# A change to a kernel

A Trainium2 kernel in raw Bass. Each change is traced through the code before it is run; then its result is given, and at the end why.

## The inputs

From the reference program:

~~~python
D_MODEL = 1024
BATCH = 1
SEQ = 256
DEPTH = 1
N_META = 16
EPS = 1e-6
SB_HEADS = 8
SB_HEAD_DIM = D_MODEL // 16
SB_WIDTH = SB_HEADS * SB_HEAD_DIM
SB_BLOCK = 128
GLA_HEADS = 4
GLA_DV = D_MODEL // 8
GLA_DK = GLA_DV // 2
GLA_WIDTH = GLA_HEADS * GLA_DV
GLA_KW = GLA_HEADS * GLA_DK
GLA_GATE_RANK = 16
GLA_TAU = 16.0
GLA_CHUNK = 64
MIX_WIDTH = SB_WIDTH + GLA_WIDTH
IN_SPLITS = [SB_WIDTH, SB_WIDTH, SB_WIDTH, GLA_KW, GLA_KW, GLA_WIDTH, GLA_WIDTH, GLA_GATE_RANK]
IN_COLS = sum(IN_SPLITS)
PEER_HEADS = 8
PEER_NKEYS = 128
PEER_TOPK = 16
PEER_QDIM = 128
PEER_HALF = PEER_QDIM // 2
N_EXPERTS = PEER_NKEYS * PEER_NKEYS
PEER_BLOCK = 256
N_HEADS = 8
HEAD_DIM = 128
ATTN_WIDTH = N_HEADS * HEAD_DIM
N_IDX_HEADS = 8
IDX_DIM = 64
TOPK_MAX = 256
CONV_WIDTH = D_MODEL
CONV_K = 3
D_FF = ((8 * D_MODEL // 3 + 255) // 256) * 256
Q_BLOCK = 128
IDX_SCALE = (N_IDX_HEADS ** -0.5) * (IDX_DIM ** -0.5)
PROJ_WIDTH = int(sum(_PROJ_SIZES))
_drawn_inputs = setup_inputs
def setup_inputs(seed=0):
    out = dict(first_inputs(seed))
    for name, value in second_inputs(seed + 1).items():
        if name != "x":
            out[name + "_2"] = value
    return out
def setup_inputs(seed=0):
    import zlib
    import numpy as np
    out = dict(_drawn_inputs(seed))
    spreads = {}
    factors = {'norm_ffn_g_2': 4.068, 'norm_final_g_2': 2.824}
    for name, (base, spread) in spreads.items():
        noise = np.random.default_rng([zlib.crc32(name.encode()), seed]).standard_normal(out[name].shape)
        drawn = base * np.exp(spread * noise) if base else spread * noise
        out[name] = __import__('jax').numpy.asarray(drawn.astype(out[name].dtype))
    for name, factor in factors.items():
        out[name] = (out[name] * factor).astype(out[name].dtype)
    return out
~~~

## The kernel

This version passes the check below. Parts that the changes do not touch are left out, as marked.

~~~python
import math
from contextlib import ExitStack
import numpy as np
import concourse.bass as bass
from concourse import mybir
F32 = mybir.dt.float32
F32R = mybir.dt.float32r
BF16 = mybir.dt.bfloat16
U32 = mybir.dt.uint32
ALU = mybir.AluOpType
ACT = mybir.ActivationFunctionType
AX = mybir.AxisListType
P = 128
D = 1024
C = D // P
META = 16
REAL = 256
T = META + REAL
EPS = 1e-6
SB_HEADS, SB_DIM = 8, 64
GLA_HEADS, GLA_DK, GLA_DV = 4, 64, 128
# ... lines 22 to 26 left out
PH, NKEYS, TOPK = 8, 128, 16
CHAINS = 2 * PH
# ... lines 29 to 43 left out
BLOCK = 1024
RING = 4
# ... lines 46 to 56 left out
FIRST, COUNT, BLOCKS = stages()
SMALL = {}
# ... lines 59 to 62 left out
    SMALL[_name] = (_at, _n)
    _at += _n
SMALL_COLS = _at
KEYS_COLS = PH * NKEYS
KIWI_COLS = C * (2 * IDX_DIM + IDX_HEADS)
TILE0 = {}
# ... lines 69 to 72 left out
    TILE0[_name] = _at
# ... lines 74 to 82 left out
VALUE_AT = [512, 768, 0, 256]
# ... lines 84 to 87 left out
def build(nc, stream, rows_dram, small_dram, keys_dram, kiwi_dram, gain_dram, x_dram, gain_rows_dram, meta_2_dram, out_dram):
    with ExitStack() as ctx:
        def sb(name, shape, dt=F32):
            return ctx.enter_context(nc.sbuf_tensor(name, shape, dt))
        def sem(name):
            return ctx.enter_context(nc.semaphore(name))
        ps = ctx.enter_context(nc.psum_tensor("ps", [P, 8, 512], F32))
        work = sb("work", [P, WORK])
        ring = sb("ring", [P, RING, BLOCK])
        res = sb("res", [P, C, T])
        w_hi = sb("w_hi", [P, RING, BLOCK], F32R)
# ... lines 99 to 102 left out
        peer_root = sb("peer_root", [P, 2])
        small = sb("small", [P, SMALL_COLS])
        ones = sb("ones", [P, P])
        eps = sb("eps", [P, 1])
# ... lines 107 to 115 left out
        var, rstd = spare[:, 0:T], spare[:, T:2 * T]
        def tokens_of(x, n):
            return x[:, 0:C * n].rearrange("p (c t) -> p c t", c=C)
# ... lines 119 to 148 left out
        vtok = one["vtok"].rearrange("p (k n) -> p k n", k=3)
        kbd = one["kbd"].rearrange("p (n t) -> p n t", n=4)
        zm = one["zm"].rearrange("p (h n) -> p h n", h=9)
# ... lines 152 to 174 left out
        sq1 = one["sq"]
# ... lines 176 to 187 left out
        peer_x = (tokens_of(x_peer, REAL), tokens_of(x_lo, REAL))
# ... lines 189 to 216 left out
        landed = [sem(f"landed{i}") for i in range(RING)]
        block_begun, w_hi_ready, w_lo_ready = sem("block_begun"), sem("w_hi_ready"), sem("w_lo_ready")
        x_hi_ready, x_lo_ready = sem("x_hi_ready"), sem("x_lo_ready")
        keys_landed, kiwi_landed = sem("keys_landed"), sem("kiwi_landed")
        x_landed = [sem(f"x_landed{i}") for i in range(4)]
        small_landed, stored = sem("small_landed"), sem("stored")
        zeroed, consts = sem("zeroed"), sem("consts")
        vec_step, act_step, pool_step = sem("vec_step"), sem("act_step"), sem("pool_step")
        tile_ready = sem("tile_ready")
        tile_taken = [sem(f"tile_taken{i}") for i in range(BANKS)]
        squares_ready, folded, sum_ready, root_ready, normed = (
            sem(n) for n in ("squares_ready", "folded", "sum_ready", "root_ready", "normed"))
        glr_ready, glr_taken, gate_logits_ready, gate_biased, gate_soft = (
            sem(n) for n in ("glr_ready", "glr_taken", "gate_logits_ready", "gate_biased",
                             "gate_soft"))
        kbd_ready, z0_ready, z_ready, z_taken, soft_ready, sp_ready, s_ready, d_ready, a_ready = (
            sem(n) for n in ("kbd_ready", "z0_ready", "z_ready", "z_taken", "soft_ready", "sp_ready",
                             "s_ready", "d_ready", "a_ready"))
        vbd_ready, sb_out_ready, sb_mixed, pe_used_sp = (
            sem(n) for n in ("vbd_ready", "sb_out_ready", "sb_mixed", "pe_used_sp"))
        z0_taken, q_zeroed = sem("z0_taken"), sem("q_zeroed")
        k_wide, wide_ready, wide_taken, mix_hi, mix_lo = (
            sem(n) for n in ("k_wide", "wide_ready", "wide_taken", "mix_hi", "mix_lo"))
        head_sq, head_sum, head_logged, head_rooted = (
            sem(n) for n in ("head_sq", "head_sum", "head_logged", "head_rooted"))
        q_exp_in, q_exp, q_decayed, k_exp, k_decayed, k_used = (
            sem(n) for n in ("q_exp_in", "q_exp", "q_decayed", "k_exp", "k_decayed", "k_used"))
        gla_masked, gla_out_ready, silu_ready, gla_mixed = (
            sem(n) for n in ("gla_masked", "gla_out_ready", "silu_ready", "gla_mixed"))
        residual, meta_values_ready = sem("residual"), sem("meta_values_ready")
        key_scores_ready, key_scores_taken, tops_shifted, tops_exp, experts_chosen, gates_ready = (
            sem(n) for n in ("key_scores_ready", "key_scores_taken", "tops_shifted", "tops_exp",
                             "experts_chosen", "gates_ready"))
        row_landed = [sem(f"row_landed{i}") for i in range(ROWS)]
        row_used, dotted, diag_ready, x_turned = (
            sem(n) for n in ("row_used", "dotted", "diag_ready", "x_turned"))
        gains_landed = sem("gains_landed")
        tok_scaled, tok_rooted, tok_kept, tok_normed, tok_turned, kept_turned, tok_squared = (
# ... lines 255 to 262 stand in the diff
        logits_ready, masked_ready, probs_ready, probs_scaled, probs_turned, turned_taken = (
            sem(n) for n in ("logits_ready", "masked_ready", "probs_ready", "probs_scaled",
                             "probs_turned", "turned_taken"))
        attn_ready, attn_taken, conv_ready, sigmoid_ready, conv_gated, mixed_ready = (
            sem(n) for n in ("attn_ready", "attn_taken", "conv_ready", "sigmoid_ready", "conv_gated",
                             "mixed_ready"))
        vis_ready = sem("vis_ready")
        gain_landed, down_ready, final_step, final_rooted, out_ready = (
            sem(n) for n in ("gain_landed", "down_ready", "final_step", "final_rooted", "out_ready"))
# ... lines 272 to 274 left out
        def split_hi(act, b, turn=None):
            if b >= BLOCKS:
                return
            t, k = (0, b % RING) if turn is None else (turn, b % RING)
            act.wait_ge(landed[k], t * 16 + 16 * (b // RING + 1))
            if turn is not None or b >= RING:
                act.wait_ge(block_begun, t * RING + (b - RING + 2))
            nc.scalar.activation(w_hi[:, k, :], ring[:, k, :], ACT.Copy).then_inc(w_hi_ready, 1)
        def split_lo(dve, b, turn=None):
            if b >= BLOCKS:
                return
            t, k = (0, b % RING) if turn is None else (turn, b % RING)
            dve.wait_ge(w_hi_ready, t * RING + (b + 1))
            nc.vector.tensor_tensor(w_lo[:, k, :], ring[:, k, :], w_hi[:, k, :].bitcast(F32),
                                    ALU.subtract).then_inc(w_lo_ready, 1)
        def operand_hi(act, n, src, ready, value, each=1, halves=(0, 1)):
            tokens = src.shape[2]
            for half in halves:
# ... lines 293 to 295 left out
                nc.scalar.activation(x_parts[tokens][0][:, c, :], src[:, c, :], ACT.Copy).then_inc(x_hi_ready, 1)
# ... lines 297 to 309 left out
        def tile_is_taken(eng, g):
            eng.wait_ge(tile_taken[BANK[g]], ORD[g] + 1)
        def tiles_are_taken(eng, g):
            for bank in range(BANKS):
                if BEFORE[g][bank]:
                    eng.wait_ge(tile_taken[bank], BEFORE[g][bank])
# ... lines 316 to 321 left out
        def _(sp):
            for piece in range(4):
                sp.dma_start(res[:, 2 * piece:2 * piece + 2, :].rearrange("p c t -> p (c t)"),
                             x_dram[:, 2 * T * piece:2 * T * (piece + 1)]).then_inc(x_landed[piece], 16)
            sp.dma_start(small[:, :], small_dram).then_inc(small_landed, 16)
# ... lines 327 to 403 left out
        def _(pe):
# ... lines 405 to 411 left out
            def column_block(b, g, tokens, turn=0, tile_turn=None, owed=False, operand=None, skip=0, parts=None, low_first=False):
# ... lines 413 to 420 left out
                for n, (c, part) in enumerate(products):
# ... lines 422 to 426 left out
                    if n == 0 or n == 1 and owed:
                        last.then_inc(block_begun, 1)
                    if low_first and n == C - 1:
                        last.then_inc(mix_lo_read, 1)
                last.then_inc(tile_ready, 1)
            def columns(name, tokens, operand, owed=False):
                b0, g0, n = FIRST[name], TILE0[name], COUNT[name]
# ... lines 434 to 442 left out
            def value_blocks(name, between=None):
# ... lines 444 to 447 left out
                for n in range(COUNT[name] // 2):
# ... lines 449 to 451 left out
                    for j in range(3):
# ... lines 453 to 455 left out
                        for c in range(C):
                            hi = w_hi[:, k:k + 2, c * P:(c + 1) * P]
                            lo = w_lo[:, k:k + 2, c * P:(c + 1) * P]
                            if j == 0:
                                i = mm(out[0:PAIR], x_meta[:, c, :, :], hi, start=c == 0, stop=False)
                                if c == 0:
                                    i.then_inc(block_begun, 1)
                                last = mm(out[0:PAIR], x_meta[:, c, :, :], lo, start=False, stop=c == C - 1)
                                if c == 0 and n:
                                    last.then_inc(block_begun, 1)
# ... lines 466 to 524 left out
            def suffix_sums(h):
                pe.wait_ge(sp_ready, h + 1)
                if h < 8:
# ... lines 528 to 533 left out
                    mm(ps[:, 7, P:2 * P], ones[:, 0:P], s[:, 2 * P:W], start=False, stop=True,
                       skip_group_check=True).then_inc(s_ready, 1)
# ... lines 536 to 542 left out
            def meta_values(half):
# ... lines 544 to 548 left out
                cols = slice(256 * half, 256 * half + 256)
                mm(ps[:, 5, cols], one["rep"][0:PAIR, :], vtok[0:PAIR, 0, cols], start=True,
                   stop=True).then_inc(meta_values_ready, 1)
            def gla_values():
                tiles_are_taken(pe, TILE0["w_in_values"] + 6)
                pe.wait_ge(gla_masked, 4)
                for h in range(GLA_HEADS):
                    o = ps[:, 2 + h // 2, 256 * (h % 2):256 * (h % 2) + 256]
                    cols = slice(512 + GLA_DV * h, 512 + GLA_DV * h + GLA_DV)
                    mm(o, vtok[:, 1, cols], A[:, h, 0:2 * P], start=True, stop=False)
                    mm(o[:, P:2 * P], vtok[:, 2, cols], A[:, h, 2 * P:W], start=False, stop=False)
                    last = mm(o, vtok[0:PAIR, 0, cols], A0[0:PAIR, h, :], start=False, stop=True)
                last.then_inc(gla_out_ready, 1)
            def gla_sums():
                pe.wait_ge(d_ready, 9)
                pe.wait_ge(head_sq, 1)
                for j in range(2):
                    last = mm(ps[:, 6 + j, :], ones[:, 0:P], sqh[:, 512 * j:512 * j + 512], start=True, stop=True)
                last.then_inc(head_sum, 1)
            def sb_values(half):
                if half:
                    tiles_are_taken(pe, TILE0["w_out"])
                else:
                    tiles_are_taken(pe, TILE0["w_in_values"] + 9)
                    pe.wait_ge(a_ready, 9)
                pe.wait_ge(vbd_ready, half + 1)
# ... lines 575 to 581 stand in the diff
            def sb_sums(half):
                pe.wait_ge(head_logged, 1)
                pe.wait_ge(head_sq, half + 2)
                mm(ps[:, 6 + half, :], one["blk64"], sqh[:, 512 * half:512 * half + 512], start=True,
                   stop=True).then_inc(head_sum, 1)
            def mixing(p):
                if p == 0:
                    tiles_are_taken(pe, 12)
# ... lines 590 to 614 left out
            b0, g0 = FIRST["w_out"], TILE0["w_out"]
            mh, ml = x_parts[REAL]
            def mix_pass(k, step):
                pe.wait_ge(mix_hi, step + 1)
                pe.wait_ge(mix_lo, step + 1)
                out, slot = bank_of(g0 + k)[:, 0:REAL], (b0 + k) % RING
                first = None
                for c in ((4, 5, 6, 7), (0, 1), (2, 3))[step]:
# ... lines 623 to 630 stand in the diff
                        first.then_inc(block_begun, 1)
                    last.then_inc(tile_ready, 1)
            for step in range(3):
                for k in range(RING):
                    if step == 0:
                        parts_ready(b0 + k)
                        bank_is_free(pe, g0 + k)
                    mix_pass(k, step)
                    if step == 0 and k == 0:
                        sb_sums(1)
            for k in range(RING, 8):
                column_block(b0 + k, g0 + k, REAL, low_first=k == 7)
            xn2 = tokens_of(sq1, REAL)
            def turn_tokens(t, bank):
                for c in range(C):
                    last = nc.tensor.transpose(ps[:, bank + c // 4, P * (c % 4):P * (c % 4) + P],
                                               xn2[:, c, P * t:P * t + P], ident[:, :])
                last.then_inc(x_turned, 1)
            def key_scores(h):
                tile_is_taken(pe, TILE0["w_peer_q"] + h)
# ... lines 651 to 659 left out
            b0, g0 = FIRST["w_peer_q"], TILE0["w_peer_q"]
            def first_query_block():
                parts_ready(b0)
                bank_is_free(pe, g0)
                out, k = bank_of(g0)[:, 0:REAL], b0 % RING
                for c in range(C - 1):
                    pe.wait_ge(peer_hi, c + 1)
                    i = mm(out, w_hi[:, k, c * P:(c + 1) * P], peer_x[0][:, c, :], start=c == 0, stop=False)
                    if c == 0:
                        i.then_inc(block_begun, 1)
                    mm(out, w_lo[:, k, c * P:(c + 1) * P], peer_x[0][:, c, :], start=False, stop=False)
                for c in range(C - 1):
                    pe.wait_ge(peer_lo, c + 1)
                    mm(out, w_hi[:, k, c * P:(c + 1) * P], peer_x[1][:, c, :], start=False, stop=False)
                c = C - 1
                pe.wait_ge(peer_hi, C)
                mm(out, w_hi[:, k, c * P:(c + 1) * P], peer_x[0][:, c, :], start=False, stop=False)
                mm(out, w_lo[:, k, c * P:(c + 1) * P], peer_x[0][:, c, :], start=False, stop=False)
# ... lines 678 to 709 stand in the diff
                    mm(ps[:, Y_BANK[t] + c // 4, P * (c % 4):P * (c % 4) + P],
                       res[:, c, META + P * t:META + P * t + P], ident[:, :], start=c % 4 == 0, stop=False,
                       skip_group_check=True)
            def add_row(n):
                t, k = n // (SLOTS // 2), n % (SLOTS // 2)
                pe.wait_ge(diag_ready, n + 1)
                for j in range(2):
                    last = mm(ps[:, Y_BANK[t] + j, :], diag[:, n % DIAGS, :],
                              gathered[:, n % ROWS, D + 512 * j:D + 512 * j + 512],
                              start=False, stop=k == SLOTS // 2 - 1, skip_group_check=True)
# ... lines 720 to 738 left out
                                               route["scaled"][:, P * c:P * c + P], ident[:, :])
                last.then_inc(kept_turned, 1)
            pe.wait_ge(key_scores_taken, PH)
            open_rows(0)
            for n in range(SLOTS):
# ... lines 744 to 749 stand in the diff
                elif n == SLOTS // 2 + 20:
                    turn_kept(0)
                elif n == SLOTS // 2 + 26:
                    turn_meta()
            def open_sums(chunks):
                for c in chunks:
                    tile_is_taken(pe, TILE0["w_out_2"] + c)
                    for t in range(2):
                        mm(ps[:, 4 + 2 * t + c // 4, P * (c % 4):P * (c % 4) + P],
                           res[:, c, META + P * t:META + P * t + P], ident[:, :], start=c % 4 == 0, stop=True,
                           skip_group_check=True)
# ... lines 761 to 776 left out
            b0, g0 = FIRST["w_in_2_features"], TILE0["w_in_2_features"]
# ... lines 778 to 829 left out
            def attention_values(n):
# ... lines 831 to 835 left out
                cols = slice(P * h, P * h + P)
# ... lines 837 to 841 left out
            b0, g0 = FIRST["w_in_2_gates"], TILE0["w_in_2_gates"]
# ... lines 843 to 867 left out
            with pe.Fori(0, turns) as i:
                for k in range(RING):
                    first, _ = row_tile(b0 + k, 0, i, HIDDEN0 + k)
                    first.then_inc(block_begun, 1)
# ... lines 872 to 877 left out
        def _(act):
            a = nc.scalar.activation
            steps = [0]
            def link(ins):
                steps[0] += 1
                ins.then_inc(act_step, 1)
                act.wait_ge(act_step, steps[0])
            def square(src, sq, piece):
                c = slice(2 * piece, 2 * piece + 2)
                a(sq[:, c, :], src[:, c, :], ACT.Square).then_inc(squares_ready, 1)
            def root(k):
# ... lines 889 to 892 left out
                a(rstd[:, 0:n], rstd[:, 0:n], ACT.Exp, scale=-0.5).then_inc(root_ready, 1)
            def take(g, out, tokens, turn=0, rows=P):
                act.wait_ge(tile_ready, turn + g + 1)
                a(out, bank_of(g)[0:rows, 0:tokens], ACT.Copy).then_inc(tile_taken[BANK[g]], 1)
            def ahead(b, turn=None):
                split_hi(act, b + LEAD, turn)
# ... lines 899 to 905 left out
            for piece in range(4):
                act.wait_ge(x_landed[piece], 16)
# ... lines 908 to 914 left out
            def gate_softness():
# ... lines 916 to 918 left out
                a(gl, gl, ACT.Ln, bias=1.0).then_inc(gate_soft, 1)
            def decays():
                act.wait_ge(q_exp_in, 1)
                a(dq, dq, ACT.Exp).then_inc(q_exp, 1)
# ... lines 923 to 929 left out
                for j in range(2):
                    i = a(kx[:, j, :], bcum[:, j, META:META + P], ACT.Exp, scale=-1.0,
                          bias=bcum[:, j, META + P - 1:META + P])
                i.then_inc(q_exp, 1)
            def own_decay(n):
# ... lines 935 to 939 left out
                a(ke[:, n % KEY_BUFS, :], bcum[:, j, at:at + P], ACT.Exp, scale=-1.0,
                  bias=bcum[:, j, mid:mid + 1]).then_inc(k_exp, 1)
            def take_wide():
                act.wait_ge(wide_ready, 1)
                for j in range(2):
                    a(A[:, 2 * j:2 * j + 2, P:2 * P].rearrange("p e (i s) -> p e i s", s=SUB),
                      ps[:, 4, REAL * j:REAL * j + REAL].rearrange("p (i e s) -> p e i s", e=2, s=SUB),
                      ACT.Copy).then_inc(wide_taken, 1)
                    a(A0[0:PAIR, 2 * j:2 * j + 2, :].rearrange("p e (i s) -> p e i s", s=SUB),
                      ps[0:PAIR, 6 + j, :].rearrange("p (i e s) -> p e i s", e=2, s=SUB),
                      ACT.Copy).then_inc(wide_taken, 1)
            a(x_meta[:, :, 0, :], tokens_of(sq1, T)[:, :, 0:META], ACT.Copy).then_inc(meta_hi, 1)
            act.wait_ge(glr_ready, 1)
            a(one["glrT"][0:GLA_RANK, :], ps[0:GLA_RANK, 6, 0:T], ACT.Copy).then_inc(glr_taken, 1)
# ... lines 954 to 966 left out
            def softness(n, cols):
# ... lines 968 to 976 left out
                a(s, s, ACT.Ln, bias=1.0).then_inc(soft_ready, 1)
            def weights(n, cols):
                act.wait_ge(d_ready, n + 1)
                a(zm[:, n, 0:cols], zm[:, n, 0:cols], ACT.Exp).then_inc(a_ready, 1)
            def head_squares(part, src, ready, at):
                act.wait_ge(ready, at)
                a(part, src, ACT.Square).then_inc(head_sq, 1)
            def head_root(k, part, src, width):
                act.wait_ge(head_sum, k + 1)
                a(part, src, ACT.Ln, scale=1.0 / width, bias=eps[:, 0:1]).then_inc(head_logged, 1)
                act.wait_ge(head_logged, k + 1)
                a(part, part, ACT.Exp, scale=-0.5).then_inc(head_rooted, 1)
            def two_banks(x):
                return x.rearrange("p (b n) -> p b n", b=2)
            def mixed_hi(c, ready, at):
                act.wait_ge(ready, at)
                a(x_parts[REAL][0][:, c, :], mix[:, c, :], ACT.Copy).then_inc(mix_hi, 1)
            for s in range(16):
# ... lines 995 to 998 left out
                else:
# ... lines 1000 to 1003 left out
                    if n % 2 == 0:
                        cols = VALUE_AT[n // 3]
                        rows = P if n % 3 else PAIR
                        take(TILE0["w_in_values"] + n, vtok[0:rows, n % 3, cols:cols + 2 * COLS], 2 * COLS, rows=rows)
# ... lines 1008 to 1010 left out
                    weights(s - 3, W if s < 11 else REAL)
                if s == 12:
                    head_squares(two_banks(sqh), ps[:, 2:4, :], gla_out_ready, 1)
                    tiles_are_taken(act, 16)
                    a(sil, feat[:, 12:16, META:], ACT.Silu).then_inc(silu_ready, 1)
# ... lines 1016 to 1043 stand in the diff
                  ps[:, 4:6, REAL * (h % 2):REAL * (h % 2) + REAL].rearrange("p x (t k) -> p t x k", t=2),
                  ACT.Copy).then_inc(key_scores_taken, 1)
            def take_query(h):
                take(TILE0["w_peer_q"] + h, qp[:, h, :], REAL)
            def gain_tokens(begin, end):
# ... lines 1049 to 1072 stand in the diff
                g = route["gate"][:, TOPK * c:TOPK * c + TOPK]
# ... lines 1074 to 1079 stand in the diff
                link(a(route["gelu"][:, n:n + 1], route["dot"][:, n:n + 1], ACT.Gelu, scale=peer_root[:, t:t + 1]))
                if n % TOPK == 0:
                    act.wait_ge(gates_ready, n // TOPK + 1)
                link(a(route["coef"][:, n:n + 1], route["gelu"][:, n:n + 1], ACT.Copy,
                       scale=route["gate"][:, n:n + 1]))
                if n >= DIAGS:
                    act.wait_ge(row_used, n - DIAGS + 1)
                a(diag[:, n % DIAGS, :], ident[:, :], ACT.Copy,
                  scale=route["coef"][:, n:n + 1]).then_inc(diag_ready, 1)
            stats = route["stats"].rearrange("p (t k) -> p t k", t=3)
            def token_squares(t):
                act.wait_ge(tok_scaled, t + 1)
                squared = gathered[:, 0, 0:D] if t else route["sc"][:, 2 * NKEYS:2 * NKEYS + D]
                link(a(squared.rearrange("p (b n) -> p b n", b=2), ps[:, (4, 2)[t]:(4, 2)[t] + 2, :],
                       ACT.Square, scale=D ** -0.5, accum_out=stats[:, t, 0:1]))
# ... lines 1095 to 1098 left out
            def second_root(t):
                act.wait_ge(tok_squared, t + 1)
                link(a(stats[:, t, 5:6], stats[:, t, 1:2], ACT.Ln, scale=stats[:, t, 3:4], bias=eps[:, 0:1]))
                a(stats[:, t, 6:7], stats[:, t, 5:6], ACT.Exp, scale=-0.5,
                  bias=stats[:, t, 4:5]).then_inc(tok_rooted, 1)
                a(stats[:, t, 7:8], stats[:, t, 2:3], ACT.Exp, scale=-0.5).then_inc(tok_rooted, 1)
            def meta_root():
# ... lines 1106 to 1108 left out
                link(a(stats[0:META, 2, 2:3], stats[0:META, 2, 0:1], ACT.Ln, bias=eps[0:META, 0:1]))
                a(stats[0:META, 2, 6:7], stats[0:META, 2, 2:3], ACT.Exp, scale=-0.5).then_inc(tok_rooted, 1)
            xn_late = tokens_of(sq_late, T)
# ... lines 1112 to 1116 left out
            def part_hi(at, half, tokens, signal):
                src, c = turned_part(half, tokens)
                act.wait_ge(tok_turned, at)
                a(x_parts[T][0][:, c, tokens], src, ACT.Copy).then_inc(signal, 1)
            def part_copy(half, tokens, signal, at):
                act.wait_ge(signal, at)
# ... lines 1123 to 1130 stand in the diff
                coefficient(n)
                if s == 12 and c + 2 < CHAINS:
                    nc.scalar.preload_act_table_set("natural_log_exp_and_others")
                    top_exp(c + 2)
                    if n == SLOTS // 2 + 12:
# ... lines 1136 to 1149 left out
                elif n == SLOTS // 2 + 31:
                    part_copy(0, slice(0, META), early_lo, 3)
                    act.wait_ge(xn_copied, 3)
                    a(x_meta[:, :, 0, :], xn_late[:, :, 0:META], ACT.Copy).then_inc(meta_hi, 1)
# ... lines 1154 to 1160 left out
            b0, g0 = FIRST["w_in_2_features"], TILE0["w_in_2_features"]
# ... lines 1162 to 1165 left out
            sq = tokens_of(sq_late, T)
# ... lines 1167 to 1173 left out
            a(two["kidup"], ps[:, 4, 0:T], ACT.Copy).then_inc(kiwi_taken, 1)
            a(two["wi"], ps[:, 5, 0:16], ACT.Copy, scale=IDX_SCALE).then_inc(kiwi_taken, 1)
# ... lines 1176 to 1194 left out
            def turned(n):
# ... lines 1196 to 1200 left out
                end = P * (t + 2)
                a(pT[:, n % 2, P:end], ps[:, 5, P:end], ACT.Copy).then_inc(turned_taken, 1)
            def outputs(n):
                t, q = n // 2, n % 2
                act.wait_ge(attn_ready, 4 * (n + 1))
                a(ya[:, 4 * q:4 * q + 4, P * t:P * t + P],
                  ps[:, 6 + n % 2, :].rearrange("p (h m) -> p h m", h=4), ACT.Copy).then_inc(attn_taken, 1)
# ... lines 1208 to 1233 left out
            act.wait_ge(tile_ready, TILE0["w_out_2"])
# ... lines 1235 to 1243 left out
            b0, g0 = FIRST["w_gate_up_2"], TILE0["w_gate_up_2"]
# ... lines 1245 to 1258 left out
            def row_operand(src, b, turn=None):
                ahead(b, turn)
                k = b % RING
                a(x_hi[:, k * REAL:(k + 1) * REAL], src, ACT.Copy).then_inc(x_hi_ready, 1)
# ... lines 1263 to 1270 left out
            for t in range(2):
# ... lines 1272 to 1275 left out
                a(final_rstd[:, t:t + 1], final_sum[:, t:t + 1], ACT.Ln, scale=1.0 / D,
                  bias=eps[:, 0:1]).then_inc(final_step, 1)
                act.wait_ge(final_step, 2 * t + 2)
                a(final_rstd[:, t:t + 1], final_rstd[:, t:t + 1], ACT.Exp, scale=-0.5).then_inc(final_rooted, 1)
        @block.vector
        def _(dve):
            v = nc.vector
            steps = [0]
            def link(ins):
                steps[0] += 1
                ins.then_inc(vec_step, 1)
                dve.wait_ge(vec_step, steps[0])
            tt, ts, stt = v.tensor_tensor, v.tensor_scalar, v.scalar_tensor_tensor
            def fold(k, sq, piece):
                n = T if k == 0 else REAL
                dve.wait_ge(squares_ready, 4 * k + piece + 1)
                if piece:
                    link(tt(sq[:, 0:2, :], sq[:, 0:2, :], sq[:, 2 * piece:2 * piece + 2, :], ALU.add))
                if piece == 3:
                    tt(var[:, 0:n], sq[:, 0, :], sq[:, 1, :], ALU.add).then_inc(folded, 1)
# ... lines 1296 to 1314 left out
            def ahead(b, turn=None):
                split_lo(dve, b + LEAD, turn)
# ... lines 1317 to 1325 left out
            for piece in range(4):
                dve.wait_ge(x_landed[piece], 16)
# ... lines 1328 to 1337 left out
            def gate_bias():
                dve.wait_ge(gate_logits_ready, 1)
                bg = SMALL["b_gate"][0]
                for j in range(2):
                    ts(gx[:, j, :], ps[:, 4 + j, 0:T], small[:, bg + j:bg + j + 1], None,
                       ALU.add).then_inc(gate_biased, 1)
# ... lines 1344 to 1355 left out
            def decayed_queries():
# ... lines 1357 to 1368 left out
                for r in (1, 0):
                    tt(km[:, :, r, :], km[:, :, 0, :], feat[:, 10:12, 0:META], ALU.mult).then_inc(k_wide, 1)
                tt(kx, kx, feat[:, 10:12, META:META + P], ALU.mult).then_inc(k_wide, 1)
# ... lines 1372 to 1379 left out
            def meta_keys():
                tiles_are_taken(dve, 8)
                for h in range(8):
                    rows = slice(64 * (h % 2), 64 * (h % 2) + 64)
                    i = v.tensor_copy(kbd[rows, h // 2, META * h:META * h + META], feat[rows, 4 + h // 2, 0:META])
                    link(i) if h < 7 else i.then_inc(kbd_ready, 1)
            def own_masks():
                dve.wait_ge(consts, CONSTS)
                dve.wait_ge(k_used, 2 * SUBS)
                for j in range(2):
                    for half in range(2):
                        cols = slice(2 * P * half, 2 * P * half + P)
# ... lines 1392 to 1411 left out
            def scaled(n):
                if n < 8:
                    dve.wait_ge(z_ready, n + 1)
                    stt(zm[:, n, :], ps[:, 5, 0:W], SB_DIM ** -0.5, one["hide"], ALU.mult,
                        ALU.add).then_inc(z_taken, 1)
                else:
                    dve.wait_ge(z0_ready, 1)
                    ts(zm[:, n, 0:REAL], ps[:, 4, 0:REAL], SB_DIM ** -0.5, None, ALU.mult).then_inc(z0_taken, 1)
            def softplus(n, cols):
# ... lines 1421 to 1423 left out
                stt(sp_[:, n % 2, 0:cols], zm[:, n, 0:cols], 0.0, soft[:, n % 2, 0:cols], ALU.max,
                    ALU.add).then_inc(sp_ready, 1)
            def log_weight(n, cols):
                dve.wait_ge(s_ready, n + 1)
                bank = 4 if n == 8 else 7
                tt(zm[:, n, 0:cols], zm[:, n, 0:cols], ps[:, bank, 0:cols], ALU.subtract).then_inc(d_ready, 1)
            def meta_value_blocks(half):
                cols = slice(256 * half, 256 * half + 256)
                dve.wait_ge(meta_values_ready, half + 1)
                tt(one["vbd"][:, cols], ps[:, 5, cols], one["bdm"][:, cols], ALU.mult).then_inc(vbd_ready, 1)
# ... lines 1434 to 1441 left out
            def gla_normed():
                dve.wait_ge(head_rooted, 1)
                tt(mix[:, 4:8, :], mix[:, 4:8, :], rh[:, 1, :].rearrange("p (h t) -> p h t", h=4),
                   ALU.mult).then_inc(gla_mixed, 1)
            def sb_normed(half):
                at = SMALL["sb_norm"][0]
                dve.wait_ge(head_rooted, half + 2)
                for c in range(2 * half, 2 * half + 2):
                    i = stt(mix[:, c, :], ps[:, 4 + half, 256 * (c % 2):256 * (c % 2) + 256],
                            small[:, at + c:at + c + 1], rh[:, 0, 256 * c:256 * c + 256], ALU.mult, ALU.mult)
                i.then_inc(sb_mixed, 1)
            def mixed_lo(c, at):
                dve.wait_ge(mix_hi, at)
                tt(x_parts[REAL][1][:, c, :], mix[:, c, :], x_parts[REAL][0][:, c, :].bitcast(F32),
                   ALU.subtract).then_inc(mix_lo, 1)
            for s in range(16):
                if s < 4:
                    ahead(12 + s)
                    if s % 2:
# ... lines 1461 to 1473 stand in the diff
                    softplus(s - 1, W if s < 9 else REAL)
                if s < 8:
# ... lines 1476 to 1493 stand in the diff
                dve.wait_ge(tile_ready, g + 1)
                tt(res[:, n, META:], res[:, n, META:], bank_of(g)[:, 0:REAL], ALU.add).then_inc(
                    tile_taken[BANK[g]], 1)
            gain2 = SMALL["norm2"][0]
            def query_lo(c):
# ... lines 1499 to 1516 stand in the diff
            hi, lo = R["hi"].bitcast(U32), R["lo"].bitcast(U32)
            cand = R["cand"]
            eq1, eq2 = (R[k].rearrange("p (s a) -> p s a", a=TOPK) for k in ("eq1", "eq2"))
            digits = iota[:, 0:TOPK].unsqueeze(1).broadcast_to([P, TOPK, TOPK])
            STEPS = 18
# ... lines 1522 to 1530 left out
            def route_step(c, step):
# ... lines 1532 to 1534 left out
                if step == 0:
                    dve.wait_ge(key_scores_taken, c % PH + 1)
# ... lines 1537 to 1584 left out
                else:
                    stt(expert[:, TOPK * c:TOPK * c + TOPK], R["i1"], float(NKEYS), R["i2"], ALU.mult,
                        ALU.add).then_inc(experts_chosen, 1)
            def gates(c, step):
                g = R["gate"][:, TOPK * c:TOPK * c + TOPK]
                if step == 0:
                    dve.wait_ge(tops_exp, c + 1)
                    mark(v.reciprocal(R["rsum"][:, c:c + 1], R["sum"][:, c:c + 1]))
                else:
                    settled()
                    ts(g, g, R["rsum"][:, c:c + 1], None, ALU.mult).then_inc(gates_ready, 1)
            def dot(n):
# ... lines 1597 to 1600 left out
                if n == 1:
                    dve.wait_ge(key_scores_ready, PH)
                if n >= 2:
                    dve.wait_ge(dotted, n - 1)
                bank = (6, 0)[t]
                v.tensor_tensor_reduce(
                    R["product"][:, D * (n % 2):D * (n % 2) + D], gathered[:, n % ROWS, 0:D],
                    ps[:, bank:bank + 2, :].rearrange("p b n -> p (b n)"), 1.0, 0.0, ALU.mult, ALU.add,
# ... lines 1609 to 1621 stand in the diff
                dve.wait_ge(row_used, SLOTS // 2 * (t + 1))
                dve.wait_ge(gains_landed, 32)
                tt(R["scaled"], ps[:, (4, 2)[t]:(4, 2)[t] + 2, :].rearrange("p b n -> p (b n)"), gain_f,
                   ALU.mult).then_inc(tok_scaled, 1)
            def square_scaled(t):
                dve.wait_ge(tok_scaled, t + 1)
                v.tensor_tensor_reduce(R["normed"], R["scaled"], R["scaled"], 1.0 / D, 0.0, ALU.mult, ALU.add,
                                       stats[:, t, 1:2]).then_inc(tok_squared, 1)
            def norm_tokens(t):
                dve.wait_ge(tok_rooted, (2, 4)[t])
                for half in range(2):
                    cols = slice(512 * half, 512 * half + 512)
                    stt(R["normed"][:, cols], R["scaled"][:, cols], stats[:, t, 6:7], gain_mix[:, cols], ALU.mult,
# ... lines 1635 to 1644 left out
            def part_lo(half, tokens, ready, at, signal):
# ... lines 1646 to 1650 left out
                tt(x_parts[T][1][:, c, tokens], src, x_parts[T][0][:, c, tokens].bitcast(F32),
                   ALU.subtract).then_inc(signal, 1)
            def take_kept(t, half):
                dve.wait_ge(kept_turned, t + 1)
                v.tensor_copy(res[:, 4 * half:4 * half + 4, META + P * t:META + P * t + P],
                              ps[:, 4 + half, :].rearrange("p (c t) -> p c t", c=4)).then_inc(residual, 1)
# ... lines 1657 to 1666 stand in the diff
                    scale_sums(0)
                elif k == 5:
                    square_scaled(0)
                elif k == 16:
                    norm_tokens(0)
# ... lines 1672 to 1692 left out
            b0, g0 = FIRST["w_in_2_features"], TILE0["w_in_2_features"]
# ... lines 1694 to 1736 left out
            for c in range(C):
# ... lines 1738 to 1748 left out
                link(i) if c < C - 1 else i.then_inc(conv_ready, 1)
# ... lines 1750 to 1801 left out
            b0, g0 = FIRST["w_gate_up_2"], TILE0["w_gate_up_2"]
# ... lines 1803 to 1811 left out
            def row_operand(src, n, b, turn=None):
# ... lines 1813 to 1815 left out
                tt(x_lo[:, part], src, x_hi[:, part].bitcast(F32), ALU.subtract).then_inc(x_lo_ready, 1)
# ... lines 1817 to 1835 left out
def kernel(**inputs):
# ... lines 1837 to 1875 left out
    small = np.concatenate([parts[k].reshape(P, n) for k, (_, n) in SMALL.items()], axis=1)
# ... lines 1877 to 1893 left out
~~~

## The check

Each version is built for the chip and then run in the instruction-level simulator with its race detector on. The run must end, and the outputs must be finite and agree with the reference within bounds. A version can fail by a data race, a semaphore race, a deadlock, NaN or inf, wrong values, a read of memory that it has not written, or a refusal by the build. The simulator fills memory that was never written with NaN and refuses most reads of bytes that still belong to an earlier tile.

## Change 1, to the kernel above

~~~diff
--- before.py
+++ after.py
@@ -255,8 +255,8 @@
             sem(n) for n in ("tok_scaled", "tok_rooted", "tok_kept", "tok_normed", "tok_turned", "kept_turned", "tok_squared"))
         early_hi, early_lo, xn_copied = sem("early_hi"), sem("early_lo"), sem("xn_copied")
         peer_hi, peer_lo, gained = sem("peer_hi"), sem("peer_lo"), sem("gained")
-        peer_squared, peer_summed, peer_logged, peer_rooted, mix_lo_read = (
-            sem(n) for n in ("peer_squared", "peer_summed", "peer_logged", "peer_rooted", "mix_lo_read"))
+        peer_squared, peer_folded, peer_summed, peer_logged, peer_rooted, mix_lo_read = (
+            sem(n) for n in ("peer_squared", "peer_folded", "peer_summed", "peer_logged", "peer_rooted", "mix_lo_read"))
         meta_hi, meta_lo = sem("meta_hi"), sem("meta_lo")
         kiwi_ready, kiwi_taken, idx_ready, idx_taken = (
             sem(n) for n in ("kiwi_ready", "kiwi_taken", "idx_ready", "idx_taken"))
@@ -575,7 +575,9 @@
                 for h in range(4 * half, 4 * half + 4):
                     o = ps[64 * (h % 2):64 * (h % 2) + 64, 4 + h // 4, 256 * (h // 2 % 2):256 * (h // 2 % 2) + 256]
                     cols = slice(64 * h, 64 * h + 64)
-                    mm(o, vtok[:, 1, cols], zm[:, h, 0:2 * P], start=True, stop=False)
+                    i = mm(o, vtok[:, 1, cols], zm[:, h, 0:2 * P], start=True, stop=False)
+                    if h in (4, 5):
+                        i.then_inc(block_begun, 1)
                     mm(o[:, P:2 * P], vtok[:, 2, cols], zm[:, h, 2 * P:W], start=False, stop=False)
                     last = mm(o, one["vbd"][:, cols], zm[:, 8, 0:2 * P], start=False, stop=True)
                 last.then_inc(sb_out_ready, 1)
@@ -623,8 +625,6 @@
                     for w, x in ((w_hi, mh), (w_hi, ml), (w_lo, mh)):
                         last = mm(out, w[:, slot, c * P:(c + 1) * P], x[:, c, :], start=step == 0 and first is None,
                                   stop=step == 2 and c == 3 and w is w_lo)
-                        if step == 0 and k == 0 and c == 4 and w is w_hi:
-                            last.then_inc(block_begun, 1)
                         first = last if first is None else first
                 if step == 2:
                     if k:
@@ -678,32 +678,26 @@
                 pe.wait_ge(peer_lo, C)
                 mm(out, w_hi[:, k, c * P:(c + 1) * P], peer_x[1][:, c, :], start=False,
                    stop=True).then_inc(tile_ready, 1)
-            def sum_squares(begin, end):
-                for c in range(begin, end):
-                    if c % 2 == 0:
-                        pe.wait_ge(peer_squared, c // 2 + 1)
-                    for t in range(2):
-                        last = mm(ps[:, 7, t:t + 1], squares[:, c, P * t:P * t + P], ones[:, 0:1],
-                                  start=c == t == 0, stop=c == C - 1, skip_group_check=True)
-                if end == C:
-                    last.then_inc(peer_summed, 1)
-            squares = tokens_of(sq1, REAL)
+            def sum_squares():
+                pe.wait_ge(peer_folded, 1)
+                for t in range(2):
+                    last = mm(ps[:, 7, t:t + 1], var[:, P * t:P * t + P], ones[:, 0:1], start=t == 0, stop=True,
+                              skip_group_check=True)
+                last.then_inc(peer_summed, 1)
             first_query_block()
-            sum_squares(0, 2)
             pe.wait_ge(keys_landed, 16)
             key_scores(0)
             for h in range(1, PH):
                 column_block(b0 + h, g0 + h, REAL, parts=peer_x)
-                if h == 1:
-                    sum_squares(2, 8)
-                else:
+                if h > 1:
                     key_scores(h - 1)
                 if h == 5:
+                    sum_squares()
+                elif h == 6:
                     pe.wait_ge(gained, C)
+                    pe.wait_ge(peer_rooted, 1)
                     turn_tokens(0, 6)
             key_scores(PH - 1)
-            tiles_are_taken(pe, g0 + PH)
-            turn_tokens(1, 0)
             X_BANK, Y_BANK = (6, 0), (4, 2)
             def open_rows(t):
                 for c in range(C):
@@ -744,6 +738,9 @@
                 if n == SLOTS // 2:
                     open_rows(1)
                 add_row(n)
+                if n == 8:
+                    tiles_are_taken(pe, g0 + PH)
+                    turn_tokens(1, 0)
                 if n == SLOTS // 2 + 18:
                     turn_normed(0, 1)
                     turn_normed(1, 2)
@@ -1016,28 +1013,45 @@
                     nc.scalar.preload_act_table_set("natural_log_exp_and_others")
                 elif s == 14:
                     head_root(0, two_banks(rh[:, 1, :]), ps[:, 6:8, :], GLA_DV)
+            wo, wq = FIRST["w_out"], FIRST["w_peer_q"]
+            gain2 = SMALL["norm2"][0]
+            def query_hi(n):
+                tile_is_taken(act, TILE0["w_out"] + n)
+                a(peer_x[0][:, n, :], res[:, n, META:], ACT.Copy,
+                  scale=small[:, gain2 + n:gain2 + n + 1]).then_inc(peer_hi, 1)
+            def query_squares(piece):
+                c = slice(2 * piece, 2 * piece + 2)
+                a(tokens_of(sq1, REAL)[:, c, :], res[:, c, META:], ACT.Square).then_inc(peer_squared, 1)
             head_squares(sqh[:, 0:512], ps[:, 4, :], sb_out_ready, 1)
+            split_hi(act, wo + 2)
             act.wait_ge(tile_ready, TILE0["w_out"])
             mixed_hi(slice(4, 8), gla_mixed, 1)
             head_root(1, rh[:, 0, 0:512], ps[:, 6, :], SB_DIM)
+            split_hi(act, wo + 3)
             head_squares(sqh[:, 512:1024], ps[:, 5, :], sb_out_ready, 2)
             mixed_hi(slice(0, 2), sb_mixed, 1)
-            ahead(FIRST["w_out"])
             head_root(2, rh[:, 0, 512:1024], ps[:, 7, :], SB_DIM)
-            ahead(FIRST["w_out"] + 1)
             mixed_hi(slice(2, 4), sb_mixed, 2)
-            gain2 = SMALL["norm2"][0]
-            for n in range(8):
-                if n > 1:
-                    ahead(FIRST["w_out"] + n)
-                if n == 7:
-                    ahead(FIRST["w_peer_q"])
-                tile_is_taken(act, TILE0["w_out"] + n)
-                a(peer_x[0][:, n, :], res[:, n, META:], ACT.Copy,
-                  scale=small[:, gain2 + n:gain2 + n + 1]).then_inc(peer_hi, 1)
-                if n % 2:
-                    c = slice(n - 1, n + 1)
-                    a(tokens_of(sq1, REAL)[:, c, :], res[:, c, META:], ACT.Square).then_inc(peer_squared, 1)
+            split_hi(act, wo + 4)
+            query_hi(0)
+            split_hi(act, wo + 5)
+            query_hi(1)
+            query_squares(0)
+            query_hi(2)
+            split_hi(act, wo + 6)
+            query_hi(3)
+            query_squares(1)
+            split_hi(act, wo + 7)
+            query_hi(4)
+            split_hi(act, wq)
+            query_hi(5)
+            query_squares(2)
+            split_hi(act, wq + 1)
+            query_hi(6)
+            split_hi(act, wq + 2)
+            query_hi(7)
+            query_squares(3)
+            split_hi(act, wq + 3)
             def take_scores(h):
                 act.wait_ge(key_scores_ready, h + 1)
                 a(sc[:, h:h + 9:8, :].rearrange("p t (x k) -> p t x k", x=2),
@@ -1049,24 +1063,6 @@
                 for c in range(begin, end):
                     a(tokens_of(sq1, REAL)[:, c, :], res[:, c, META:], ACT.Copy,
                       scale=small[:, gain2 + c:gain2 + c + 1]).then_inc(gained, 1)
-            ahead(FIRST["w_peer_q"] + 1)
-            take_query(0)
-            take_scores(0)
-            ahead(FIRST["w_peer_q"] + 2)
-            for h in range(1, PH):
-                take_query(h)
-                if h > 1:
-                    take_scores(h - 1)
-                if h < 6:
-                    ahead(FIRST["w_peer_q"] + h + 2)
-                if h == 1:
-                    act.wait_ge(peer_summed, 1)
-                    a(peer_root[:, :], ps[:, 7, 0:2], ACT.Ln, scale=1.0 / D, bias=eps[:, 0:1]).then_inc(peer_logged, 1)
-                    act.wait_ge(peer_logged, 1)
-                    a(peer_root[:, :], peer_root[:, :], ACT.Exp, scale=-0.5).then_inc(peer_rooted, 1)
-                if h < 5:
-                    gain_tokens(2 * h - 2, 2 * h)
-            take_scores(PH - 1)
             def top_exp(c):
                 act.wait_ge(tops_shifted, c + 1)
                 act.wait_ge(peer_rooted, 1)
@@ -1074,6 +1070,27 @@
                 t = c // PH
                 a(g, g, ACT.Exp, scale=peer_root[:, t:t + 1],
                   accum_out=route["sum"][:, c:c + 1]).then_inc(tops_exp, 1)
+            take_query(0)
+            take_scores(0)
+            split_hi(act, wq + 4)
+            for h in range(1, PH):
+                take_query(h)
+                if h < 6:
+                    split_hi(act, wq + h + 4)
+                if h > 1:
+                    take_scores(h - 1)
+                if h == 4:
+                    act.wait_ge(peer_folded, 1)
+                    gain_tokens(0, 4)
+                elif h == 5:
+                    gain_tokens(4, C)
+                    act.wait_ge(peer_summed, 1)
+                    a(peer_root[:, :], ps[:, 7, 0:2], ACT.Ln, scale=1.0 / D, bias=eps[:, 0:1]).then_inc(peer_logged, 1)
+                    act.wait_ge(peer_logged, 1)
+                    a(peer_root[:, :], peer_root[:, :], ACT.Exp, scale=-0.5).then_inc(peer_rooted, 1)
+            top_exp(0)
+            take_scores(PH - 1)
+            top_exp(1)
             def coefficient(n):
                 act.wait_ge(dotted, n + 1)
                 t = n // (SLOTS // 2)
@@ -1123,8 +1140,6 @@
                 src, c = turned_part(half, tokens)
                 a(xn_late[:, c, tokens], src, ACT.Copy).then_inc(xn_copied, 1)
             act.wait_ge(consts, CONSTS)
-            for c in range(2):
-                top_exp(c)
             nc.scalar.preload_act_table_set("gelu_and_others")
             for n in range(SLOTS):
                 c, s = n // TOPK, n % TOPK
@@ -1461,13 +1476,17 @@
                         take_feature(12 + s)
                 else:
                     n = s - 4
-                    if n % 3 == 0:
+                    if n % 3 == 0 and n < 9:
                         ahead(FIRST["w_in_values"] + 2 * (n // 3))
                         ahead(FIRST["w_in_values"] + 2 * (n // 3) + 1)
                     if n % 2:
                         cols = VALUE_AT[n // 3]
                         rows = P if n % 3 else PAIR
                         take(TILE0["w_in_values"] + n, vtok[0:rows, n % 3, cols:cols + 2 * COLS], 2 * COLS, rows=rows)
+                    if n == 9:
+                        meta_value_blocks(0)
+                        split_lo(dve, FIRST["w_out"])
+                        split_lo(dve, FIRST["w_out"] + 1)
                 if 2 <= s < 11:
                     log_weight(s - 2, W if s < 10 else REAL)
                 if 1 <= s < 10:
@@ -1476,18 +1495,17 @@
                     scaled(s)
                 if s == 1:
                     scaled(8)
-                elif s == 13:
-                    meta_value_blocks(0)
                 elif s == 14:
                     gla_gated()
+                    gla_normed()
+            wo, wq = FIRST["w_out"], FIRST["w_peer_q"]
             meta_value_blocks(1)
-            gla_normed()
             mixed_lo(slice(4, 8), 1)
+            split_lo(dve, wo + 2)
             sb_normed(0)
+            split_lo(dve, wo + 3)
             mixed_lo(slice(0, 2), 2)
-            ahead(FIRST["w_out"])
             sb_normed(1)
-            ahead(FIRST["w_out"] + 1)
             mixed_lo(slice(2, 4), 3)
             def add_tile(name, n):
                 g = TILE0[name] + n
@@ -1499,18 +1517,26 @@
                 dve.wait_ge(peer_hi, c + 1)
                 stt(peer_x[1][:, c, :], res[:, c, META:], small[:, gain2 + c:gain2 + c + 1],
                     peer_x[0][:, c, :].bitcast(F32), ALU.mult, ALU.subtract).then_inc(peer_lo, 1)
-            for n in range(8):
-                if n > 1:
-                    ahead(FIRST["w_out"] + n)
-                if n == 7:
-                    dve.wait_ge(mix_lo_read, 1)
-                    for c in range(4):
-                        query_lo(c)
+            add_tile("w_out", 0)
+            add_tile("w_out", 1)
+            for n in range(2, 7):
+                split_lo(dve, wo + n + 2)
                 add_tile("w_out", n)
+            split_lo(dve, wq + 1)
+            dve.wait_ge(mix_lo_read, 1)
+            for c in range(4):
+                query_lo(c)
+            add_tile("w_out", 7)
             for c in range(4, C):
                 query_lo(c)
-            for n in range(2):
-                ahead(FIRST["w_peer_q"] + n)
+            split_lo(dve, wq + 2)
+            split_lo(dve, wq + 3)
+            def fold_squares():
+                sq = tokens_of(sq1, REAL)
+                for piece in range(1, 4):
+                    dve.wait_ge(peer_squared, piece + 1)
+                    link(tt(sq[:, 0:2, :], sq[:, 0:2, :], sq[:, 2 * piece:2 * piece + 2, :], ALU.add))
+                tt(var[:, 0:REAL], sq[:, 0, :], sq[:, 1, :], ALU.add).then_inc(peer_folded, 1)
             R = route
             v1, v2_ = R["v"][:, 0:TOPK], R["v"][:, TOPK:2 * TOPK]
             ix, pos = R["ix"].bitcast(U32), R["pos"].bitcast(U32)
@@ -1609,13 +1635,13 @@
                     R["dot"][:, n:n + 1]).then_inc(dotted, 1)
             for step in range(STEPS):
                 route_step(0, step)
-            for n in range(2, PH):
-                ahead(FIRST["w_peer_q"] + n)
-                for step in range(3 * (n - 2), 3 * (n - 1)):
-                    route_step(1, step)
-            for c in range(2):
-                gates(c, 0)
-                gates(c, 1)
+            for n in range(4, 10):
+                split_lo(dve, wq + n)
+                if n == 4:
+                    fold_squares()
+                else:
+                    for step in range(STEPS * (n - 5) // 5, STEPS * (n - 4) // 5):
+                        route_step(1, step)
             stats = route["stats"].rearrange("p (t k) -> p t k", t=3)
             xn_late = tokens_of(sq_late, T)
             def scale_sums(t):
@@ -1657,10 +1683,13 @@
             for n in range(SLOTS):
                 c, s = n // TOPK, n % TOPK
                 dot(n)
+                if n == 0:
+                    gates(0, 0)
+                    gates(0, 1)
                 if c + 2 < CHAINS:
                     for step in ((0, 1), (2, 3))[s] if s < 2 else (s + 2,):
                         route_step(c + 2, step)
-                if c and c + 1 < CHAINS and s in (2, 3):
+                if c + 1 < CHAINS and s in (2, 3):
                     gates(c + 1, s - 2)
                 k = n - SLOTS // 2
                 if k == 3:
~~~

### Trace

1. The hunks, in order.
   - Semaphore `peer_folded` is added.
   - `sb_values`: the first matmul of h = 4 and of h = 5 increments `block_begun`.
   - `mix_pass`: the two `block_begun` increments at step 0, k 0, c 4 go.
   - PE: `sum_squares` reads `var` instead of `sq1` and moves to h = 5. `turn_tokens(0, 6)` moves to h = 6 and `turn_tokens(1, 0)` to row 8.
   - ACT: the `w_out` splits, `query_hi` and squares are reordered. `gain_tokens` moves to h = 4 and 5, the root to h = 5, and `top_exp(0)`, `top_exp(1)` to either side of `take_scores(PH - 1)`.
   - DVE: `split_lo(wo)` and `split_lo(wo + 1)` follow `meta_value_blocks(0)`. `gla_normed` moves into s = 14. The splits are reordered, `fold_squares` is new, and `gates(0)` and `gates(1)` move into the row loop.

2. Do the `block_begun` counts still mean the same? `split_hi(b)` waits for `b - RING + 2`. With values at wv, pair 0 raises the count to wv+1 and later pairs add two, so pair 3 leaves wv+7 = wo-1. The old `w is w_hi` test met two products, so it added 2; h = 4 and h = 5 also add 2, giving wo+1. The three increments of step 2, `if k:`, then give wo+4. The totals agree. The earlier release is safe when `sb_values(1)` follows the last value pair: it first runs `tiles_are_taken(pe, TILE0["w_out"])`, so every value tile was finished and copied. Trainium's TensorE page says matmuls complete in program order, so the slots of wo-2 and wo-1 are no longer read.

3. Is every block split once and in order? ACT: wo+2, wo+3, wo+4 to wo+7, wq to wq+3, wq+4, then `wq + h + 4` for h = 1 to 5, up to wq+9. The old lists with a lead of two gave the same set. DVE: wo, wo+1 at n = 9; wo+2, wo+3; `wo + n + 2` for n = 2 to 6, ending at wo+8 = wq; wq+1, wq+2, wq+3; wq+4 to wq+9. Nothing is missed or doubled.

4. Can the `w_out` chain lock?
   - `split_hi(wo+2)` needs count wo, from h = 4. That needs `vbd_ready` 2, which DVE gives before `split_lo(wo+2)`. `head_squares(..., sb_out_ready, 1)` runs before the split, so `sb_sums(0)` can proceed whichever side of `sb_values(1)` it stands.
   - Step 0 needs parts wo to wo+3. DVE puts wo+3 after `sb_normed(0)`, which needs `head_rooted` 2, from ACT's `head_root(1)` ahead of its split wo+3. Closed.
   - Middle: ACT `split_hi(wo+7)` needs wo+5, block wo+4 begun; its low part is DVE's n = 2, done before `add_tile` 2.
   - Last: `split_hi(wq+2)` needs wo+8, block wo+7 begun; its low part came before `add_tile` 5. Then `mix_lo_read` fires, DVE runs `query_lo(0..3)` with `peer_hi` at least 4 and `add_tile` 7, and ACT's `query_hi(7)` follows. `split_hi(wq+3)` needs wq+1, from `first_query_block`, which starts on `peer_hi` 1. Each edge points backwards.

5. Does `gla_normed` at s = 14 lock DVE before tile 11 and `meta_value_blocks(1)`? It waits for `head_rooted` 1, from ACT's s = 14 `head_root(0)`, which needs `gla_sums`. That waits for `d_ready` 9 (DVE s = 10) and `head_sq` 1 (ACT s = 12). None needs the later DVE work, unless PE runs `sb_values(1)` before `gla_sums`; the call order is in left-out lines. The printed waits give no cycle.

6. Can the query loop lock now that `split_hi` precedes `take_scores`? At h = 2 ACT waits for count wq+4, block wq+3 begun. PE reaches it after `key_scores(1)`, with score 0 already taken. At h = 3 it waits for wq+5; PE first passes `key_scores(2)`, with scores 0 and 1 taken, and needs `split_lo(wq+4)`. DVE issues that after `route_step(0, ...)`, which needs only `key_scores_taken` 1. At h = 5 it waits for wq+7, block wq+6 begun, which lies behind `sum_squares`. The fold follows `split_lo(wq+4)` on DVE and needs ACT's four squares, all issued. Block wq+6 also needs its low part, behind `route_step(1, 0..2)`, needing two scores. ACT has taken four by then. No cycle.

7. Are the folded squares right? DVE waits for `peer_squared` 2, 3, 4, each sum passes `link`, and the final add writes `var[:, 0:REAL]`. Piece 0 is covered since ACT's queue is strict FIFO and its increments come in sequence. PE waits for `peer_folded`. ACT also waits for it before `gain_tokens` overwrites `sq1`. Contracting `var` over partitions with `ones[:, 0:1]` gives [128, 1] per t, the same sum of 1024 squares. Other users of `spare` stand in left-out lines; the printed ones are the norm's.

8. Does PSUM bank 7 survive? The t = 0 matmul has `start`, t = 1 does not. The skill's PSUM page says the first clears the bank's bits, so t = 1 overwrites column 1, and column 0 keeps its data. ACT's `Ln` reads after `peer_summed`. `turn_tokens(0, 6)` writes banks 6 and 7 only after `peer_rooted` 1, which comes after that read. Closed.

9. Does moving `turn_tokens(1, 0)` to row 8 starve or race? Its bank 0 pair is used by `dot` from row 128, `(6, 0)[t]`. It keeps its `tiles_are_taken`, and its source is `sq1`, complete at `gained` C. PE's row 8 comes after dots 0 to 8, which use `x_turned` 1. A pool wait on `x_turned`, or a gather buffer over `sq1`, would be in left-out lines.

10. Do the gates arrive? ACT runs `top_exp(0)` and `top_exp(1)` after `peer_rooted`. The second needs `tops_shifted` 2, from DVE's `route_step(1, ...)`, whose ranges are 0-3, 3-7, 7-10, 10-14, 14-18: all eighteen. `gates(0)` follows `dot(0)`, and `coefficient(0)` waits for `dotted` 1, then `gates_ready` 1; both are ahead of `dot(1)` on DVE. `gates(1)` is now at rows 2 and 3 through `c + 1 < CHAINS`, long before row 16. `gates(2)` was already at rows 18 and 19. Each chain is served once.

11. Weighing: the riskiest new accesses are the early release of the weight slots, closed by `tiles_are_taken(pe, TILE0["w_out"])`, and the reuse of bank 7, closed by `pe.wait_ge(peer_rooted, 1)`. What stays open is the hidden order of `gla_sums` and hidden aliases of `spare` and `sq1`. The printed lines show no fault, so the forecast is a pass.

Verdict before the run: it passes the check (chance of passing: 74 in 100).

### Result

The version passed the check. It also gave the right result on a Trainium2 chip.

## Why change 1 passed

A near version deadlocked:

~~~text
DeadlockException: Deadlock detected!
simulate(): machine quiescent with 27 timeline(s) still parked — deadlock:
  core 0 I-12538: parked on SemWait { wait: SyncWait { sync_type: semaphore, id: 106, ant_name: Some("w_lo_ready"), wait_mode: sem_ge_reg, wait_value: None, wait_reg: Some("SP_tmp_69") }, receive_overhead_ns: 0 }
  core 0 I-172: parked on SemWait { wait: SyncWait { sync_type: semaphore, id: 177, ant_name: Some("experts_chosen"), wait_mode: sem_ge_imm, wait_value: Some(1), wait_reg: None }, receive_overhead_ns: 8 }
[cut]
~~~

From that version to this one:

~~~diff
--- before.py
+++ after.py
@@ -577,5 +577,5 @@
                     cols = slice(64 * h, 64 * h + 64)
                     i = mm(o, vtok[:, 1, cols], zm[:, h, 0:2 * P], start=True, stop=False)
-                    if h == 4:
+                    if h in (4, 5):
                         i.then_inc(block_begun, 1)
                     mm(o[:, P:2 * P], vtok[:, 2, cols], zm[:, h, 2 * P:W], start=False, stop=False)
~~~

The weakest place is the moved `block_begun` count. Call the first `w_out` block wo. The value pairs leave the count at wo - 1 (pair 0 adds one, the other three pairs two each). `split_hi(act, wo + 2)` waits for wo and `split_hi(act, wo + 3)` for wo + 1. The removed increments in `mix_pass` added two; `if h in (4, 5):` adds two before the `mix_pass` loop starts.

The rule comes from the code: for `split_hi(act, wo + 3)`, `act.wait_ge(block_begun, t * RING + (b - RING + 2))` needs the count before the increments of step 2 can follow. With only `if h == 4:` the count stops at wo. ACT stays at `split_hi(act, wo + 3)`, PE stays at `sb_sums(1)` in step 0, after k = 0, whose `head_sq` wait needs the `head_squares` that ACT has behind that split, and the next increments lie in step 2, behind it. The printed part of the message names two waiters, and both fit this: one on `w_lo_ready`, with an SP register, likely a refill wait, and one on `experts_chosen` 1. The stuck ACT and PE waits are likely, as the list is cut.

The early release is safe because `tiles_are_taken(pe, TILE0["w_out"])` precedes h = 4, so the value blocks have been read.

The trace in hindsight. The forecast was right. Step 2 decided it: it counted two increments removed and two added, from wo - 1 to wo + 1, which is exactly what the near version lacks by one. Step 4 uses the same count for `split_hi(wo+2)`; for wo+3 it follows only the `head_rooted` edge and leaves the count wo + 1 to step 2. Step 3's "a lead of two" is not printed, though the set it gives agrees with the explicit new calls. Step 5 left the place of `gla_sums` open, and step 9 left open hidden waits on `x_turned` and buffers over `sq1`; step 11 also names `spare`. The passing run and the chip result show that none of these breaks the kernel.

To carry over. When increments of a counting semaphore move from one group of instructions to another, recount the total before each wait that sits between the old and the new place, and check that the earlier release still follows the last read of the slot it frees.
